# A change to a kernel

A Trainium2 kernel in raw Bass. Each change is traced through the code before it is run; then its result is given, and at the end why.

## The inputs

From the reference program:

~~~python
D_MODEL = 1024
BATCH = 1
SEQ = 512
DEPTH = 2
DEC_BATCH = 8
DEC_SEQ = 8
PAST_LEN = 2048
PAGE_SIZE = 128
N_MIXERS = 2
N_MLSTM = (DEPTH + 1) // 2
N_SWA = DEPTH // 2
MLSTM_HEADS = 4
MLSTM_DV = D_MODEL // MLSTM_HEADS
MLSTM_DK = MLSTM_DV // 2
MLSTM_CHUNK = 64
SWA_HEAD_DIM = 64
SWA_HEADS = D_MODEL // SWA_HEAD_DIM
SWA_KV_HEADS = 4
SWA_GROUP = SWA_HEADS // SWA_KV_HEADS
WINDOW = 128
ROT_DIM = SWA_HEAD_DIM // 4
ROPE_THETA = 500000.0
D_FF = 2816
CONV_W = 3
EPS = 1e-6
kernel_name = 'hybrid_mlstm_swa_convglu_step'
_drawn_inputs = setup_inputs
def setup_inputs(seed: int = 0) -> dict:
    key = jax.random.key(seed)
    ks = jax.random.split(key, 24)
    f32 = jnp.float32
    nrm = lambda k, shape, s: jax.random.normal(k, shape, f32) * s
    w_buf = min(WINDOW, PAST_LEN)
    mlstm_in_width = 2 * MLSTM_HEADS * MLSTM_DK + 2 * MLSTM_HEADS * MLSTM_DV + 2 * MLSTM_HEADS
    swa_in_width = (SWA_HEADS + 2 * SWA_KV_HEADS) * SWA_HEAD_DIM
    b_gates = jnp.concatenate([
        nrm(ks[0], (N_MLSTM, MLSTM_HEADS), 0.1),
        3.0 + nrm(ks[1], (N_MLSTM, MLSTM_HEADS), 0.1)], axis=-1)
    return {
        'x_prompt': nrm(ks[2], (BATCH, SEQ, D_MODEL), 1.0),
        'x_sample': nrm(ks[3], (DEC_BATCH, DEC_SEQ, D_MODEL), 1.0),
        'state_mlstm_C': nrm(ks[4], (N_MLSTM, DEC_BATCH, MLSTM_HEADS, MLSTM_DK, MLSTM_DV), 0.1),
        'state_mlstm_n': nrm(ks[5], (N_MLSTM, DEC_BATCH, MLSTM_HEADS, MLSTM_DK), 0.5),
        'state_mlstm_m': nrm(ks[6], (N_MLSTM, DEC_BATCH, MLSTM_HEADS), 1.0),
        'cache_swa_k': nrm(ks[7], (N_SWA, DEC_BATCH, w_buf, SWA_KV_HEADS, SWA_HEAD_DIM), 1.0),
        'cache_swa_v': nrm(ks[8], (N_SWA, DEC_BATCH, w_buf, SWA_KV_HEADS, SWA_HEAD_DIM), 1.0),
        'state_ffn_conv': nrm(ks[9], (DEPTH, DEC_BATCH, CONV_W - 1, D_FF), 1.0),
        'norm_mix': 1.0 + nrm(ks[10], (DEPTH, D_MODEL), 0.02),
        'norm_ffn': 1.0 + nrm(ks[11], (DEPTH, D_MODEL), 0.02),
        'w_mlstm_in': nrm(ks[12], (N_MLSTM, D_MODEL, mlstm_in_width), D_MODEL ** -0.5),
        'b_mlstm_gates': b_gates,
        'mlstm_head_norm': 1.0 + nrm(ks[13], (N_MLSTM, MLSTM_HEADS * MLSTM_DV), 0.02),
        'w_mlstm_out': nrm(ks[14], (N_MLSTM, MLSTM_HEADS * MLSTM_DV, D_MODEL), (MLSTM_HEADS * MLSTM_DV) ** -0.5),
        'w_swa_qkv': nrm(ks[15], (N_SWA, D_MODEL, swa_in_width), D_MODEL ** -0.5),
        'swa_q_norm': 1.0 + nrm(ks[16], (N_SWA, SWA_HEAD_DIM), 0.02),
        'swa_k_norm': 1.0 + nrm(ks[17], (N_SWA, SWA_HEAD_DIM), 0.02),
        'swa_sinks': nrm(ks[18], (N_SWA, SWA_HEADS), 0.5),
        'w_swa_out': nrm(ks[19], (N_SWA, SWA_HEADS * SWA_HEAD_DIM, D_MODEL), (SWA_HEADS * SWA_HEAD_DIM) ** -0.5),
        'w_ffn_up': nrm(ks[20], (DEPTH, D_MODEL, 2 * D_FF), D_MODEL ** -0.5),
        'ffn_conv_w': nrm(ks[21], (DEPTH, CONV_W, D_FF), CONV_W ** -0.5),
        'ffn_conv_b': nrm(ks[22], (DEPTH, D_FF), 0.02),
        'w_ffn_down': nrm(ks[23], (DEPTH, D_FF, D_MODEL), D_FF ** -0.5),
    }
def setup_inputs(seed=0):
    import zlib
    import numpy as np
    out = dict(_drawn_inputs(seed))
    spreads = {}
    factors = {'mlstm_head_norm': 4.544,
     'swa_q_norm': 8.0,
     'swa_k_norm': 2.834,
     'swa_sinks': 64.0,
     'ffn_conv_b': 4.068}
    for name, (base, spread) in spreads.items():
        noise = np.random.default_rng([zlib.crc32(name.encode()), seed]).standard_normal(out[name].shape)
        drawn = base * np.exp(spread * noise) if base else spread * noise
        out[name] = __import__('jax').numpy.asarray(drawn.astype(out[name].dtype))
    for name, factor in factors.items():
        out[name] = (out[name] * factor).astype(out[name].dtype)
    return out
~~~

## The kernel

This version passes the check below. Parts that the changes do not touch are left out, as marked.

~~~python
import concourse.bass as bass
from concourse import mybir
from contextlib import ExitStack
D = 1024
SEQ = 512
NB, TB = 8, 8
NS = NB * TB
T = SEQ + NS
HALF = T // 2
KD = D // 128
FF = 2816
KF = FF // 128
TT = 5
ROWS = [128, 128, 128, 128, NS]
MH, DK, DV = 4, 128, 256
AH, KVH, HD = 16, 4, 64
WIN = 128
# ... lines 18 to 21 left out
KEYS = WIN + NS
# ... lines 23 to 30 left out
for _name, _count in SEGS:
    SEG0[_name] = _n
    _n += _count
# ... lines 34 to 41 stand in the diff
    COFF[_name] = (_n, _n + _count)
# ... lines 43 to 48 stand in the diff
    ctx = ExitStack()
    with ctx:
        ctx.enter_context(nc.allow_non_contiguous_dma(reason="small state vectors"))
        def sb(name, shape, dt=f32, into=ctx):
            return into.enter_context(nc.sbuf_tensor(name, shape, dt))
# ... lines 54 to 59 left out
        hnH = sb("hnH", [128, KD, T], f16)
# ... lines 61 to 67 left out
        sqsum = sb("sqsum", [128, T])
        sq = sb("sq", [128, T])
        rstd = sb("rstd", [128, T])
        ntmp = sb("ntmp", [128, 2, T])
        def const(name, rows=128):
# ... lines 73 to 79 stand in the diff
        rowsD = sb("rowsD", [5, D], into=ph)
        sq8 = sb("sq8", [128, KD, T], into=ph)
        ph.close()
        ph = ExitStack()
        qT = sb("qT", [128, MH, T], into=ph)
        kT = sb("kT", [128, MH, T], into=ph)
        vM = sb("vM", [128, TT, MH * DV], into=ph)
        so = sb("so", [128, KD, T], into=ph)
        C0 = sb("C0", [128, 2, NB, DV], into=ph)
        Cp = sb("Cp", [128, 2, DV], into=ph)
# ... lines 90 to 92 left out
        n0T = sb("n0T", [128, 32], into=ph)
        R = sb("R", [4, 2 * SEQ + 3 * NS], into=ph)
        gcol = sb("gcol", [128, TT, 8], into=ph)
        kw = sb("kw", [128, 4, MH * DK], into=ph)
        kts = sb("kts", [NS, MH * DK], into=ph)
        early = ExitStack()
        gwS = sb("gwS", [128, KD, 64], into=early)
        gwH = sb("gwH", [128, KD, 64], f16, into=early)
        gwL = sb("gwL", [128, KD, 64], f16, into=early)
        FG = sb("FG", [4, T], into=early)
        GL = sb("GL", [4, T], into=early)
        GA2 = sb("GA2", [4, T], into=early)
        GM = sb("GM", [4, T], into=early)
# ... lines 106 to 125 stand in the diff
        qtok = sb("qtok", [128, TT, 3 * 512], into=ph)
        sqx = sb("sqx", [128, TT, 512], into=ph)
        qTT = sb("qTT", [128, 2, 4, SEQ], into=ph)
        qS = sb("qS", [128, 2, NB, 4 * TB], into=ph)
        kTT = sb("kTT", [128, 2, T], into=ph)
        Kc = sb("Kc", [128, NB, 256], into=ph)
# ... lines 132 to 142 left out
        ph = ExitStack()
# ... lines 144 to 150 left out
        ph = ExitStack()
        ytok = sb("ytok", [128, TT, D], into=ph)
        ph.close()
        PS = ctx.enter_context(nc.psum_tensor("PS", [128, 8, 512], f32))
# ... lines 155 to 158 left out
        dC, dX, dRows, dGate, dMisc = sem("dC"), sem("dX"), sem("dRows"), sem("dGate"), sem("dMisc")
# ... lines 160 to 167 left out
        def link(which, eng, ins):
            s = {"A": chA, "V": chV, "P": chP}[which]
            chains[which] += 1
            ins.then_inc(s, 1)
            eng.wait_ge(s, chains[which])
        nrm = [{s: sem(f"norm{i}_{s}") for s in ("ps", "rs", "tmp", "hi", "lo")} for i in range(4)]
        free = {s: sem(s + "_free") for s in ("qk", "v", "o", "mout", "qkv", "sout", "down0", "down1")}
        tile_done = {s: sem(s + "_tile_done") for s in ("v", "qkv")}
        gsem = {s: sem("gate_" + s) for s in ("w_hi", "w_lo", "ps", "in", "softplus", "scans", "rows", "tr", "cols", "m_out", "kt", "kw", "kts")}
        hsem = {s: sem("head_" + s) for s in ("s", "rows", "e1", "e1b", "dt", "e", "w", "kwm", "num", "cp", "cpi", "cs",
                                              "csi", "abs", "hs", "sq", "ss", "rs", "f", "hi", "lo", "ntr", "nin")}
        dC0 = [sem("dC0a"), sem("dC0b")]
        c_out = [sem("c_outa"), sem("c_outb")]
# ... lines 181 to 231 left out
        def pe_tm_seg(pe, name, chunks, ready=None):
            with pe.Fori(0, chunks) as c:
                for u in range(4):
                    num, slot, _ = unit(name, c, u)
                    pe.wait_ge(lo_ready, num + 1)
                    for tt in range(TT):
                        if u == 0:
                            pe.wait_ge(free[name], TT * c + tt + 1)
                        rows = ROWS[tt]
# ... lines 241 to 379 left out
        def dve_ffn(dve, L):
            up, down, f = f"up{L}", f"down{L}", ff[L]
            with dve.Fori(0, KF // 2) as i:
                for s in range(2):
# ... lines 384 to 390 left out
                    nc.vector.scalar_tensor_tensor(
                        out=acc[:, s, 0:CC], in0=G[:, s, 1:1 + CC], scalar=pff[:, t, 33 + 3 * L:34 + 3 * L],
                        in1=acc[:, s, 0:CC], op0=ALU.mult, op1=ALU.add).then_inc(f["conv"], 1)
# ... lines 394 to 424 left out
        def pool_ffn(pool, L):
# ... lines 426 to 428 left out
            with pool.Fori(0, KF // 2) as i:
                for s in range(2):
                    t = 2 * i + s
                    pool.wait_ge(f["conv"], t + 1)
                    nc.gpsimd.tensor_copy(
                        G[:, s, 2 + SEQ:GC].rearrange("p (b c) -> p b c", c=2 + TB)[:, :, 0:2],
                        pff[:, t, 16 * L:16 * L + 16].rearrange("p (b c) -> p b c", c=2)).then_inc(f["hist"], 1)
                    pool.wait_ge(f["gate"], t + 3)
                    nc.gpsimd.tensor_copy(convO[:, L, t, 0:2], G[:, s, SEQ:SEQ + 2])
                    nc.gpsimd.tensor_copy(
                        convO[:, L, t, 2:NCO].rearrange("p (b c) -> p b c", c=2),
# ... lines 440 to 445 stand in the diff
        ITEMS = [(n, j) for n in range(4) for j in range(KVH)] + [(-1, b) for b in range(NB)]
        NI = len(ITEMS)
# ... lines 448 to 474 left out
        def _(pe):
            pe.wait_ge(dC, 32)
            pe.wait_ge(dX, 16 * TT)
# ... lines 478 to 495 left out
            pe.wait_ge(gsem["w_lo"], 1)
            pe.wait_ge(nrm[0]["rs"], 1)
            for k in range(KD):
                pe.wait_ge(nrm[0]["lo"], k + 1)
                for a, b in THREE:
                    for hf in range(2):
                        m = nc.tensor.matmul(PS[0:64, 6 + hf, 0:HALF], (gwH, gwL)[a][:, k, :],
                                             (hnH, hnL)[b][:, k, HALF * hf:HALF * (hf + 1)],
                                             start=(k == 0 and (a, b) == THREE[0]),
                                             stop=(k == KD - 1 and (a, b) == THREE[2]))
            m.then_inc(gsem["ps"], 1)
            pe.wait_ge(par_in, 2)
            pe_fm_seg(pe, "qk", None, lambda u: pe.wait_ge(gsem["in"], 2) if u == 3 else None)
# ... lines 509 to 515 stand in the diff
                    nc.tensor.transpose(PS[0:r, 5, 8 * tt + 4 * j:8 * tt + 4 * j + 4],
                                        row[:, 128 * tt:128 * tt + r], ident[0:4, 0:4])
            nc.tensor.transpose(PS[:, 5, 64:96], n0r[:, :], ident[0:32, 0:32]).then_inc(gsem["tr"], 1)
            pe.wait_ge(free["qk"], 4 + 8)
            for tt in range(TT):
                if tt >= 2:
                    pe.wait_ge(gsem["kw"], tt - 1)
# ... lines 523 to 526 left out
                m.then_inc(gsem["kt"], 1)
            pe.wait_ge(free["v"], TT + 9)
            def o_banks(u):
                if u == 2:
                    pe.wait_ge(free["v"], TT + 10)
                    pe.wait_ge(gsem["cols"], 1)
# ... lines 533 to 542 stand in the diff
                for j, (bank, c0) in enumerate(((2, 0), (3, 0), (7, 192), (3, 384))):
                    n = SEQ - 128 * j
                    nc.tensor.matmul(PS[:, bank, c0:c0 + n], kT[:, h, 128 * j:128 * (j + 1)],
                                     qT[:, h, 128 * j:SEQ], start=True, stop=True)
# ... lines 547 to 575 stand in the diff
                for hf in range(2):
                    for e in range(2):
                        m = nc.tensor.matmul(PS[:, 4 + hf, 0:HALF], ones, ntmp[:, e, HALF * hf:HALF * (hf + 1)],
# ... lines 579 to 597 stand in the diff
                        for g in range(2):
                            b = 4 * g + 2 * rnd + i
                            m = nc.tensor.matmul(PS[:, banks[g], 256 * i:256 * (i + 1)],
                                                 kwm[32 * g:32 * (g + 1), b, :],
                                                 vM[32 * g:32 * (g + 1), 4, 256 * h:256 * (h + 1)],
                                                 start=True, stop=True)
# ... lines 604 to 614 stand in the diff
                      lambda u: pe.wait_ge(hsem["nin"], 1) if u == 3 else None)
            pe_norm(pe, 1, res["mout"][1], KD)
            pe.wait_ge(nrm[1]["rs"], 1)
            pe_ffn(pe, 0)
            pe_norm(pe, 2, res["down0"][1], KD)
            pe_tm_seg(pe, "qkv", 3, lambda k: pe.wait_ge(nrm[2]["lo"], k + 1))
            pe.wait_ge(nrm[2]["rs"], 1)
            pe.wait_ge(free["qkv"], TT * 4)
# ... lines 623 to 651 left out
            def scores(x):
# ... lines 653 to 656 left out
                if n >= 0:
                    J, p = divmod(j, 2)
                    lo = 0 if n else 128
# ... lines 660 to 669 left out
                else:
                    b = j
                    nc.tensor.matmul(PS[:, b0, 0:KEYS], ident16[:, :],
                                     mask16[:, 256 + KEYS * b:256 + KEYS * (b + 1)], start=True, stop=False,
                                     skip_group_check=True)
                    for kv in range(KVH):
# ... lines 676 to 679 left out
                        m = nc.tensor.matmul(PS[32 * kv:32 * kv + 32, b0, WIN:KEYS], q,
                                             kTT[64 * p:64 * p + 64, J, SEQ:T], start=False, stop=True,
                                             skip_group_check=True)
# ... lines 683 to 740 left out
            pe.wait_ge(nrm[3]["rs"], 1)
# ... lines 742 to 753 left out
        def _(act):
            for s in ("qk", "o"):
                act.sem_inc(free[s], 4)
            act.sem_inc(free["qkv"], TT)
            for L in range(2):
                act.sem_inc(ff[L]["gate"], 2)
            for tt in (0, 2, 4):
                act.wait_ge(x_tr, tt + 1)
                r = ROWS[tt]
                nc.scalar.activation(xT[:, :, 128 * tt:128 * tt + r],
                                     PS[:, 2 * (tt % 4):2 * (tt % 4) + 2, :].rearrange("p a (k t) -> p (a k) t", t=128)
                                     [:, :, 0:r], ACT.Copy).then_inc(xA, 1)
# ... lines 766 to 777 left out
            act.wait_ge(dGate, 16 * 3)
            act.wait_ge(gsem["w_hi"], 1)
# ... lines 780 to 786 stand in the diff
                                 scale=1.0 / WSCALE).then_inc(gsem["in"], 1)
            act.wait_ge(gsem["in"], 2)
            link("A", act, nc.scalar.activation(GL[:, :], FG[:, :], ACT.Abs))
            link("A", act, nc.scalar.activation(GL[:, :], GL[:, :], ACT.Exp, scale=-1.0))
            nc.scalar.activation(GL[:, :], GL[:, :], ACT.Ln, bias=ones[0:4, 0:1]).then_inc(gsem["softplus"], 1)
# ... lines 792 to 798 left out
            act.wait_ge(gsem["scans"], 1)
# ... lines 800 to 803 left out
            nc.scalar.activation(WS[:, SEQ:T], WS[:, SEQ:T], ACT.Exp).then_inc(gsem["rows"], 1)
            act.preload_act_table(ACT.Sigmoid)
            act_splits(act, "v", 2)
            act.wait_ge(gsem["cols"], 1)
            for j in range(4):
                act.wait_ge(gsem["kt"], j + 1)
# ... lines 810 to 812 left out
                m.then_inc(gsem["kw"], 1)
            act.wait_ge(gsem["kt"], TT)
            nc.scalar.activation(kts[:, :], PS[0:NS, 6, :], ACT.Copy).then_inc(gsem["kts"], 1)
            with act.Fori(0, 2) as i:
                for u in range(4):
                    n = unit("o", i, u)
                    act.wait_ge(unit_used, n[0] + 1)
# ... lines 820 to 852 stand in the diff
                nc.scalar.activation(rstd[:, :], rstd[:, :], ACT.Exp, scale=-0.5).then_inc(hsem["rs"], 1)
                for e, hs in enumerate((hsA, hsB)):
                    act.wait_ge(hsem["f"], 2 * h + e + 1)
                    nc.scalar.activation(hnH[:, 2 * h + e, :], hs[:, :], ACT.Copy).then_inc(hsem["hi"], 1)
            act.wait_ge(hsem["ntr"], 1)
            nc.scalar.activation(nrow[:, :], PS[0:36, 7, 0:DK], ACT.Copy).then_inc(hsem["nin"], 1)
# ... lines 859 to 862 left out
            def rms(c):
                act.wait_ge(asem["rss"], c + 1)
                link("A", act, nc.scalar.activation(rss[:, :, :], rss[:, :, :], ACT.Ln, bias=eps, scale=1.0 / HD))
                nc.scalar.activation(rss[:, :, :], rss[:, :, :], ACT.Exp, scale=-0.5).then_inc(asem["rs"], 1)
            act.wait_ge(asem["cz"], 1)
            for c in range(3):
# ... lines 869 to 872 left out
                for tt in range(TT):
# ... lines 874 to 878 left out
                    nc.scalar.activation(dst, src, ACT.Copy, scale=1.0 / WSCALE).then_inc(free["qkv"], 1)
                split_act(act, ahead(unit("qkv", c, 3)))
            rms(2)
            for g in range(0, NTR, 2):
                tr_evac(act, lambda o, i: nc.scalar.activation(o, i, ACT.Copy), g, asem["trA"])
            def exps(x):
# ... lines 885 to 887 left out
                if n >= 0:
                    lo = 0 if n else 128
# ... lines 890 to 895 left out
                else:
                    nc.scalar.activation(P[:, x % 2, 0:KEYS], PS[:, 2 * (x % 2), 0:KEYS], ACT.Exp,
                                         bias=s[:, 2, 0:1], scale=HD ** -0.5, accum_out=s[:, 4, 0:1])
                    w = 1
                nc.scalar.activation(s[:, 5, 0:w], s[:, 3, 0:w], ACT.Exp).then_inc(asem["e"], 1)
# ... lines 901 to 906 left out
            for x in range(NI):
                n, j = ITEMS[x]
                act.wait_ge(asem["t"], x + 1)
                if n != 0:
                    if x:
                        act.wait_ge(asem["o"], x)
                    if n > 0:
                        nc.scalar.activation(PT[:, 0, :], PS[:, 4, :], ACT.Copy).then_inc(asem["ptA"], 1)
# ... lines 915 to 926 left out
            for tt in (0, 2, 4):
                act.wait_ge(ytr, tt + 1)
                r = ROWS[tt]
                nc.scalar.activation(ytok[0:r, tt, :].rearrange("p (a b) -> p a b", a=2),
                                     PS[0:r, 2 * (tt % 4):2 * (tt % 4) + 2, :], ACT.Copy).then_inc(yA, 1)
        @block.vector
        def _(dve):
            dve.sem_inc(free["v"], TT)
# ... lines 935 to 941 left out
            dve.wait_ge(dC, 32)
            nc.vector.tensor_copy(ident16[:, :], ident)
            nc.vector.tensor_copy(mask16[:, :], masks).then_inc(masks_in, 1)
# ... lines 945 to 954 left out
            dve.wait_ge(gsem["w_hi"], 2)
            nc.vector.scalar_tensor_tensor(out=gwL[:, :, :], in0=gwS[:, :, :], scalar=WSCALE, in1=gwH[:, :, :],
                                           op0=ALU.mult, op1=ALU.subtract).then_inc(gsem["w_lo"], 1)
            dve.wait_ge(par_in, 2)
            dve_norm(dve, 0, 0)
# ... lines 960 to 977 stand in the diff
            nc.vector.tensor_scalar(R[:, 2 * SEQ:2 * SEQ + NS], GM[:, SEQ:T], -1.0, None, ALU.mult)
            nc.vector.tensor_tensor(samples(R[:, 2 * SEQ + 2 * NS:]), m0.to_broadcast([4, NB, TB]),
                                    samples(GM[:, SEQ:T]), ALU.subtract)
            nc.vector.tensor_tensor(samples(WS[:, SEQ:T]), samples(LI[:, SEQ:T]),
                                    samples(GM[:, SEQ:T])[:, :, TB - 1:TB].to_broadcast([4, NB, TB]),
                                    ALU.subtract).then_inc(gsem["scans"], 1)
# ... lines 984 to 986 left out
            for c in range(2):
                for u in range(3):
                    split_dve(dve, ahead(unit("v", c, u)))
                for tt in range(TT):
                    tm_done(dve, "v", c, tt)
                    nc.vector.tensor_scalar(vM[0:ROWS[tt], tt, 512 * c:512 * (c + 1)], PS[0:ROWS[tt], tt, :],
                                            1.0 / WSCALE, None, ALU.mult).then_inc(free["v"], 1)
                split_dve(dve, ahead(unit("v", c, 3)))
            dve.wait_ge(gsem["tr"], 1)
            nc.vector.tensor_copy(gcol[:, 0:4, :].rearrange("p a b -> p (a b)"), PS[:, 5, 0:32])
            nc.vector.tensor_copy(gcol[0:NS, 4, :], PS[0:NS, 5, 32:40])
            nc.vector.tensor_copy(n0T[:, :], PS[:, 5, 64:96]).then_inc(gsem["cols"], 1)
            dve.wait_ge(gsem["cols"], 1)
            with dve.Fori(0, 2) as i:
# ... lines 1001 to 1049 stand in the diff
                                                                  scalar=pd[:, 2 * h + e, 4:5], in1=rstd[:, :],
                                                                  op0=ALU.mult, op1=ALU.mult))
                    nc.vector.tensor_tensor(hs[:, :], hs[:, :], so[:, 2 * h + e, :], ALU.mult).then_inc(hsem["f"], 1)
                for e, hs in enumerate((hsA, hsB)):
# ... lines 1054 to 1077 stand in the diff
            dve_norm(dve, 2, 1)
            def norm_rope(c, last):
                nh = 8 if c < 2 else 4
# ... lines 1081 to 1084 left out
                dve.wait_ge(free["qkv"], TT * (c + 2))
                link("V", dve, nc_.tensor_tensor(s, x, x, ALU.mult))
# ... lines 1087 to 1089 left out
                dve.wait_ge(asem["rs"], c + 1)
# ... lines 1091 to 1100 left out
                for tt in range(TT):
                    lo, hi = x4[tt][:, :, 0:8], x4[tt][:, :, 8:16]
                    cs, sn = (const(t)[:, 8 * tt:8 * tt + 8].unsqueeze(1).to_broadcast([128, nh, 8])
# ... lines 1104 to 1107 left out
                for tt in range(TT):
                    lo, hi = x4[tt][:, :, 0:8], x4[tt][:, :, 8:16]
# ... lines 1110 to 1116 left out
            dve.wait_ge(asem["kz"], 16 * TB)
# ... lines 1118 to 1127 left out
            def maxima(x):
# ... lines 1129 to 1131 left out
                if n >= 0:
                    lo, w = (0 if n else 128), 4
# ... lines 1134 to 1138 left out
                link("V", dve, nc.vector.tensor_reduce(mx, src, AX.X, ALU.max))
                link("V", dve, nc.vector.scalar_tensor_tensor(out=s[:, 1, 0:w], in0=s[:, 0, 0:w], scalar=HD ** -0.5,
                                                              in1=sink, op0=ALU.mult, op1=ALU.max))
                nc.vector.tensor_scalar(s[:, 2, 0:w], s[:, 1, 0:w], -1.0, None, ALU.mult)
                nc.vector.tensor_tensor(s[:, 3, 0:w], sink, s[:, 1, 0:w], ALU.subtract).then_inc(asem["m"], 1)
            def normalise(x):
# ... lines 1145 to 1148 left out
                link("V", dve, nc.vector.tensor_tensor(s[:, 4, 0:w], s[:, 4, 0:w], s[:, 5, 0:w], ALU.add))
                link("V", dve, nc.vector.reciprocal(s[:, 4, 0:w], s[:, 4, 0:w]))
                if n >= 0:
                    lo = 0 if n else 128
# ... lines 1153 to 1188 left out
        def _(sp):
            def load(n, src, cols=1024):
                num, slot, _turn = n
                if not (isinstance(num, int) and num < RING):
                    sp.wait_ge(lo_ready, num - (RING - 1))
                sp.dma_start(stage[:, slot, 0:cols].rearrange("p (k c) -> p k c", k=src.shape[1]), src) \
                    .then_inc(staged[slot], 16)
# ... lines 1196 to 1230 left out
        def _(pool):
            def load(dst, src, s):
                pool.dma_start(dst, src).then_inc(s, 16)
# ... lines 1234 to 1237 left out
                    outs[0] += 1
                pool.dma_start(dst, src).then_inc(s, 16)
            for tt in range(4):
# ... lines 1241 to 1247 stand in the diff
            load(rowsF[0:32, :], I["state_ffn_conv"].rearrange("l b r c -> (l b r) c"), dRows)
            pool.dma_start(rowsF[32:38, :], I["ffn_conv_w"].rearrange("l j c -> (l j) c")).then_inc(dGate, 16)
            pool.dma_start(rowsF[38:40, :], I["ffn_conv_b"]).then_inc(dRows, 16)
            nc.gpsimd.memset(gwS[:, :, :], 0.0).then_inc(gsem["w_hi"], 1)
            pool.wait_ge(gsem["w_hi"], 1)
            win = I["w_mlstm_in"][0].rearrange("(k p) c -> p k c", p=128)
            g0 = 2 * MH * DK + 2 * MH * DV
            load(gwS[:, :, 0:4], win[:, :, g0:g0 + 4], dGate)
# ... lines 1256 to 1261 stand in the diff
            load_c(0)
            load_c(1)
            for name in ("k", "v"):
                store(O["sample_" + name][0, :, 0:WIN - TB], I["cache_swa_" + name][0, :, TB:WIN])
            pool.wait_ge(gsem["rows"], 1)
            store(O["prompt_m"].rearrange("a b h -> h (a b)"), GB[:, SEQ - 1:SEQ], gsem["m_out"])
            store(O["sample_m"][0].rearrange("b h -> h b"),
                  GB[:, SEQ:T].rearrange("p (b t) -> p b t", t=TB)[:, :, TB - 1], gsem["m_out"])
            for h in range(MH):
                pool.wait_ge(hsem["csi"], 2 * h + 2)
                store(O["sample_C"][0, :, h].rearrange("b d e -> d b e"), C0[:, h % 2, :, :], c_out[h % 2])
                store(O["prompt_C"][0, 0, h], Cp[:, h % 2, :], c_out[h % 2])
                if h + 2 < MH:
                    pool.wait_ge(c_out[h % 2], 32 * (h // 2 + 1))
# ... lines 1276 to 1279 left out
            pool.wait_ge(gsem["m_out"], 32)
            pool.wait_ge(c_out[0], 64)
            pool.wait_ge(c_out[1], 64)
            pool.wait_ge(out_done, 16 * outs[0])
            pool.wait_ge(nrm[1]["lo"], 1)
# ... lines 1285 to 1292 left out
            for t in range(TB):
                load(sinkr[t:128:TB, :], I["swa_sinks"].rearrange("a h -> h a"), asem["kz"])
            pool.wait_ge(asem["rope"], 3)
            pool.wait_ge(free["qkv"], TT * 4)
# ... lines 1297 to 1302 left out
            pool.wait_ge(nrm[3]["lo"], 1)
# ... lines 1304 to 1315 left out
def constants():
    import numpy as np
    c = np.zeros((128, NCONST), np.float32)
    def put(name, a, rows=128):
        lo, hi = COFF[name]
# ... lines 1321 to 1362 left out
def kernel(**inputs):
# ... lines 1364 to 1370 left out
    I = {n: nc.dram_tensor("in_" + n, a.shape, f32, kind="ExternalInput").ap() for n, a in arrays.items()}
# ... lines 1372 to 1375 left out
~~~

## The check

Each version is built for the chip and then run in the instruction-level simulator with its race detector on. The run must end, and the outputs must be finite and agree with the reference within bounds. A version can fail by a data race, a semaphore race, a deadlock, NaN or inf, wrong values, a read of memory that it has not written, or a refusal by the build. The simulator fills memory that was never written with NaN and refuses most reads of bytes that still belong to an earlier tile.

## Change 1, to the kernel above

~~~diff
--- before.py
+++ after.py
@@ -34,8 +34,9 @@
 UNITS = _n
 DOWN_K = [6, 6, 5, 5]
 CONST = [("ident", 128), ("ones", 128), ("sel", 4 * 128), ("cmask", 128), ("bmask", NS), ("blk", NB),
-         ("cos", TT * 8), ("sin", TT * 8), ("keep", T), ("drop", T), ("eps", 1),
-         ("pmask", 256), ("smask", NB * KEYS)]
+         ("cos", TT * 8), ("sin", TT * 8), ("eps", 1),
+         ("pmask", 256), ("smask", NB * KEYS),
+         ("keep", T), ("drop", T)]
 COFF = {}
 _n = 0
 for _name, _count in CONST:
@@ -43,6 +44,7 @@
     _n += _count
 NCONST = _n
 NKEPT = COFF["pmask"][0]
+NMASK = COFF["keep"][0] - NKEPT
 def build(nc, I, O):
     f32, f16, bf16 = mybir.dt.float32, mybir.dt.float16, mybir.dt.bfloat16
     ALU, ACT, AX = mybir.AluOpType, mybir.ActivationFunctionType, mybir.AxisListType
@@ -73,7 +75,7 @@
             a, b = COFF[name]
             return C[0:rows, a:b]
         ident, ones, eps = const("ident"), const("ones"), const("eps")
-        masks = hnH[:, :, :].rearrange("p k t -> p (k t)").bitcast(f32)[:, 0:NCONST - NKEPT]
+        masks = hnH[:, :, :].rearrange("p k t -> p (k t)").bitcast(f32)[:, 0:NMASK]
         ph = ExitStack()
         xtok = sb("xtok", [128, TT, D], into=ph)
         rowsF = sb("rowsF", [40, FF], into=ph)
@@ -106,20 +108,20 @@
         LI = sb("LI", [4, T], into=early)
         GB = sb("GB", [4, T], into=early)
         WS = sb("WS", [4, T], into=early)
+        scanm = sb("scanm", [4, 2 * T], into=early)
         early.close()
-        wbuf = sb("wbuf", [128, 1280 + NS], into=ph)
-        dtmp = sb("dtmp", [128, 4 * 128 + NS], into=ph)
+        wbuf = sb("wbuf", [128, 2, 1280 + NS], into=ph)
         kwm = sb("kwm", [NS, NB, DK], into=ph)
         wsm = sb("wsm", [NS, NB], into=ph)
-        wis = sb("wis", [128, 2 * NS], into=ph)
-        e1b = sb("e1b", [128, SEQ], into=ph)
-        qs = sb("qs", [128, NS], into=ph)
-        nqp = sb("nqp", [128, NS], into=ph)
+        wis = sb("wis", [128, 2, 2 * NS], into=ph)
+        e1b = sb("e1b", [128, 2, SEQ], into=ph)
+        qs = sb("qs", [128, 2, NS], into=ph)
+        nqp = sb("nqp", [128, 2, NS], into=ph)
         dec = sb("dec", [128, NB], into=ph)
         nmul = sb("nmul", [128, NB], into=ph)
         nnew = sb("nnew", [128, 36], into=ph)
         nrow = sb("nrow", [36, DK], into=ph)
-        hsA = sb("hsA", [128, T], into=ph)
+        hsA = sqsum
         hsB = sb("hsB", [128, T], into=ph)
         ph.close()
         ph = ExitStack()
@@ -440,6 +442,8 @@
                         G[:, s, 2 + SEQ:GC].rearrange("p (b c) -> p b c", c=2 + TB)[:, :, TB:TB + 2]) \
                         .then_inc(f["tail"], 1)
                     pool.wait_ge(f["tail"], t + 1)
+        wcol = [0, 512, 896, 1152]
+        MEMORY_BANKS = ((0, 2), (3, 7))
         TRANSPOSES = [("cache", i) for i in range(4)] + [("q", (c, tt)) for c in range(2) for tt in range(TT)] \
             + [("k", tt) for tt in range(TT)]
         NTR = len(TRANSPOSES)
@@ -509,7 +513,7 @@
             pe.wait_ge(free["qk"], 4 + 7)
             pe_tm_seg(pe, "v", 2)
             pe.wait_ge(gsem["rows"], 1)
-            pe.wait_ge(dMisc, 16 * 3)
+            pe.wait_ge(dMisc, 16 * 4)
             for tt in range(TT):
                 r = ROWS[tt]
                 for j, row in enumerate((LI, WS)):
@@ -533,10 +537,13 @@
                 if u == 3:
                     pe.wait_ge(gsem["kts"], 1)
             pe_fm_seg(pe, "o", None, o_banks)
-            wcol = [0, 512, 896, 1152]
             def head_scores(h):
                 if h == 0:
                     pe.wait_ge(free["o"], 4 + 8)
+                else:
+                    pe.wait_ge(hsem["w"], h)
+                if h >= 2:
+                    pe.wait_ge(hsem["csi"], 2 * h - 2)
                 sel = const("sel", 4)[:, 128 * h:128 * (h + 1)]
                 nc.tensor.matmul(PS[:, 0, :], sel, R[:, 0:SEQ], start=True, stop=True)
                 nc.tensor.matmul(PS[:, 7, 0:3 * NS], sel, R[:, 2 * SEQ:], start=True, stop=True)
@@ -547,29 +554,33 @@
                 nc.tensor.matmul(PS[0:NS, 7, 448:512], kT[:, h, SEQ:T], qT[:, h, SEQ:T],
                                  start=True, stop=True).then_inc(hsem["s"], 1)
                 if h:
-                    pe.wait_ge(hsem["hs"], h)
+                    pe.wait_ge(hsem["e1b"], h)
+                if h >= 2:
+                    pe.wait_ge(hsem["hs"], h - 1)
                 nc.tensor.matmul(PS[:, 1, :], sel, R[:, SEQ:2 * SEQ], start=True, stop=True).then_inc(hsem["e1"], 1)
             def head_sums(h):
+                w = wbuf[:, h % 2]
                 pe.wait_ge(hsem["w"], h + 1)
                 if h:
-                    pe.wait_ge(hsem["csi"], 2 * h)
+                    pe.wait_ge(hsem["rs"], h)
+                    pe.wait_ge(hsem["hs"], h)
                 for bank in (4, 5, 6):
                     for j in range(4):
                         lhs = ones if bank == 6 else vM[:, j, 256 * h + 128 * (bank - 4):][:, 0:128]
-                        nc.tensor.matmul(PS[:, bank, 128 * j:SEQ], lhs, wbuf[:, wcol[j]:wcol[j] + SEQ - 128 * j],
+                        nc.tensor.matmul(PS[:, bank, 128 * j:SEQ], lhs, w[:, wcol[j]:wcol[j] + SEQ - 128 * j],
                                          start=(j == 0), stop=(j == 3), skip_group_check=True)
                 pe.wait_ge(dC0[h % 2], 16 * (h // 2 + 1))
-                pe.wait_ge(hsem["e1b"], h + 1)
+                pe.wait_ge(hsem["e1b"], min(h + 2, MH))
                 for e in range(2):
                     nc.tensor.matmul(PS[:, 1, NS * e:NS * (e + 1)], vM[0:NS, 4, 256 * h + 128 * e:][:, 0:128],
-                                     wbuf[0:NS, 1280:1280 + NS], start=True, stop=False, skip_group_check=True)
+                                     w[0:NS, 1280:1280 + NS], start=True, stop=False, skip_group_check=True)
                     for b in range(NB):
                         nc.tensor.matmul(PS[:, 1, NS * e + TB * b:NS * e + TB * (b + 1)],
-                                         C0[:, h % 2, b, 128 * e:128 * (e + 1)], qs[:, TB * b:TB * (b + 1)],
+                                         C0[:, h % 2, b, 128 * e:128 * (e + 1)], qs[:, h % 2, TB * b:TB * (b + 1)],
                                          start=False, stop=(b == NB - 1), skip_group_check=True)
-                nc.tensor.matmul(PS[:, 1, 2 * NS:3 * NS], ones[0:NS, :], wbuf[0:NS, 1280:1280 + NS],
+                nc.tensor.matmul(PS[:, 1, 2 * NS:3 * NS], ones[0:NS, :], w[0:NS, 1280:1280 + NS],
                                  start=True, stop=False, skip_group_check=True)
-                nc.tensor.matmul(PS[:, 1, 2 * NS:3 * NS], ones, nqp[:, :], start=False, stop=True,
+                nc.tensor.matmul(PS[:, 1, 2 * NS:3 * NS], ones, nqp[:, h % 2, :], start=False, stop=True,
                                  skip_group_check=True).then_inc(hsem["num"], 1)
             def head_norm(h):
                 pe.wait_ge(hsem["sq"], 2 * h + 2)
@@ -579,19 +590,18 @@
                                              start=(e == 0), stop=(e == 1))
                 m.then_inc(hsem["ss"], 1)
             def head_memory(h):
+                if h + 1 < MH:
+                    pe.wait_ge(hsem["w"], h + 2)
                 for j in range(4):
-                    nc.tensor.matmul(PS[:, 6, 0:DV], kw[:, j, 128 * h:128 * (h + 1)],
+                    nc.tensor.matmul(PS[:, 7, 0:DV], kw[:, j, 128 * h:128 * (h + 1)],
                                      vM[:, j, 256 * h:256 * (h + 1)], start=(j == 0), stop=(j == 3))
                 for j in range(4):
-                    nc.tensor.matmul(PS[:, 6, 256:257], kw[:, j, 128 * h:128 * (h + 1)], ones[:, 0:1],
+                    nc.tensor.matmul(PS[:, 7, 256:257], kw[:, j, 128 * h:128 * (h + 1)], ones[:, 0:1],
                                      start=(j == 0), stop=(j == 3))
                 pe.wait_ge(hsem["kwm"], h + 1)
-                nc.tensor.matmul(PS[:, 6, 257:257 + NB], kts[:, 128 * h:128 * (h + 1)], wsm[:, :],
+                nc.tensor.matmul(PS[:, 7, 257:257 + NB], kts[:, 128 * h:128 * (h + 1)], wsm[:, :],
                                  start=True, stop=True).then_inc(hsem["cp"], 1)
-                if h + 1 < MH:
-                    pe.wait_ge(hsem["e1b"], h + 2)
-                pe.wait_ge(hsem["rs"], h + 1)
-                for rnd, banks in enumerate(((1, 4), (5, 6))):
+                for rnd, banks in enumerate(MEMORY_BANKS):
                     if rnd == 1:
                         pe.wait_ge(hsem["cpi"], h + 1)
                     for i in range(2):
@@ -604,11 +614,11 @@
                     m.then_inc(hsem["cs"], 1)
             head_scores(0)
             for h in range(MH):
-                head_sums(h)
                 if h + 1 < MH:
                     head_scores(h + 1)
+                head_sums(h)
+                head_memory(h)
                 head_norm(h)
-                head_memory(h)
             pe.wait_ge(hsem["csi"], 2 * MH)
             nc.tensor.transpose(PS[0:36, 7, 0:DK], nnew[:, :], ident).then_inc(hsem["ntr"], 1)
             pe_fm_seg(pe, "mout", lambda k: pe.wait_ge(hsem["lo"], k + 1),
@@ -780,7 +790,7 @@
             nc.scalar.activation(gwH[:, :, :], gwS[:, :, :], ACT.Copy, scale=WSCALE).then_inc(gsem["w_hi"], 1)
             act_norm(act, 0)
             act.wait_ge(gsem["ps"], 1)
-            act.wait_ge(dMisc, 16 * 3)
+            act.wait_ge(dMisc, 16 * 4)
             nc.scalar.activation(halves(LI[:, :]), PS[0:4, 6:8, 0:HALF], ACT.Identity, bias=gb[:, 0:1],
                                  scale=1.0 / WSCALE).then_inc(gsem["in"], 1)
             nc.scalar.activation(halves(FG[:, :]), PS[32:36, 6:8, 0:HALF], ACT.Identity, bias=gb[:, 1:2],
@@ -820,33 +830,31 @@
                     nc.scalar.activation(halves(so[:, 4 * i + u, :]), pair(u), ACT.Sigmoid, scale=1.0 / WSCALE) \
                         .then_inc(free["o"], 1)
                     split_act(act, ahead(n))
-            wcol = [0, 512, 896, 1152]
             act.preload_act_table_set("natural_log_exp_and_others")
             def head_exps(h):
+                w = wbuf[:, h % 2]
                 act.wait_ge(hsem["dt"], h + 1)
                 for j in range(4):
                     a = gcol[:, j, h:h + 1]
-                    nc.scalar.activation(wbuf[:, wcol[j]:wcol[j] + 128], dtmp[:, 128 * j:128 * (j + 1)],
-                                         ACT.Exp, bias=a)
+                    nc.scalar.activation(w[:, wcol[j]:wcol[j] + 128], w[:, wcol[j]:wcol[j] + 128], ACT.Exp, bias=a)
                     if j < 3:
-                        nc.scalar.activation(wbuf[:, wcol[j] + 128:wcol[j] + SEQ - 128 * j],
+                        nc.scalar.activation(w[:, wcol[j] + 128:wcol[j] + SEQ - 128 * j],
                                              PS[:, 0, 128 * (j + 1):SEQ], ACT.Exp, bias=a)
-                nc.scalar.activation(wbuf[0:NS, 1280:1280 + NS], dtmp[0:NS, 512:512 + NS], ACT.Exp,
+                nc.scalar.activation(w[0:NS, 1280:1280 + NS], w[0:NS, 1280:1280 + NS], ACT.Exp,
                                      bias=gcol[0:NS, 4, h:h + 1]).then_inc(hsem["e"], 1)
                 act.wait_ge(hsem["e1"], h + 1)
-                nc.scalar.activation(e1b[:, :], PS[:, 1, :], ACT.Copy).then_inc(hsem["e1b"], 1)
-            wcol = [0, 512, 896, 1152]
+                nc.scalar.activation(e1b[:, h % 2, :], PS[:, 1, :], ACT.Copy).then_inc(hsem["e1b"], 1)
             act.wait_ge(gsem["m_out"], 32)
             head_exps(0)
             for h in range(MH):
+                if h + 1 < MH:
+                    head_exps(h + 1)
                 act.wait_ge(hsem["num"], h + 1)
                 nc.scalar.activation(sq[:, 0:SEQ], PS[:, 6, :], ACT.Abs)
                 nc.scalar.activation(sq[:, SEQ:T], PS[:, 1, 2 * NS:3 * NS], ACT.Abs).then_inc(hsem["abs"], 1)
                 act.wait_ge(hsem["hs"], h + 1)
                 nc.scalar.activation(ntmp[:, 0, :], hsA[:, :], ACT.Square).then_inc(hsem["sq"], 1)
                 nc.scalar.activation(ntmp[:, 1, :], hsB[:, :], ACT.Square).then_inc(hsem["sq"], 1)
-                if h + 1 < MH:
-                    head_exps(h + 1)
                 act.wait_ge(hsem["ss"], h + 1)
                 link("A", act, nc.scalar.activation(halves(rstd[:, :]), PS[:, 4:6, 0:HALF], ACT.Ln, bias=eps,
                                                     scale=1.0 / DV))
@@ -960,18 +968,18 @@
             dve.wait_ge(gsem["softplus"], 1)
             link("V", dve, nc.vector.scalar_tensor_tensor(out=GL[:, :], in0=FG[:, :], scalar=0.0, in1=GL[:, :],
                                                           op0=ALU.min, op1=ALU.subtract))
-            link("V", dve, nc.vector.tensor_tensor_scan(GB[:, :], const("keep", 4), GL[:, :], 0.0,
+            dve.wait_ge(dMisc, 16 * 4)
+            link("V", dve, nc.vector.tensor_tensor_scan(GB[:, :], scanm[:, 0:T], GL[:, :], 0.0,
                                                         ALU.mult, ALU.add))
             link("V", dve, nc.vector.tensor_tensor(LI[:, :], LI[:, :], GB[:, :], ALU.subtract))
             link("V", dve, nc.vector.tensor_copy(GA2[:, :], LI[:, :]))
-            dve.wait_ge(dMisc, 16 * 3)
             def samples(a):
                 return a.rearrange("p (b t) -> p b t", t=TB)
             m0 = m0T[:, :].unsqueeze(2)
             nc.vector.tensor_scalar(GA2[:, 0:1], LI[:, 0:1], 0.0, None, ALU.max)
             link("V", dve, nc.vector.tensor_tensor(samples(GA2[:, SEQ:T])[:, :, 0:1], samples(LI[:, SEQ:T])[:, :, 0:1],
                                                    m0, ALU.max))
-            link("V", dve, nc.vector.tensor_tensor_scan(GM[:, :], const("drop", 4), GA2[:, :], 0.0,
+            link("V", dve, nc.vector.tensor_tensor_scan(GM[:, :], scanm[:, T:2 * T], GA2[:, :], 0.0,
                                                         ALU.add, ALU.max))
             nc.vector.tensor_tensor(GB[:, :], GB[:, :], GM[:, :], ALU.add)
             nc.vector.tensor_scalar(R[:, 0:SEQ], GM[:, 0:SEQ], -1.0, None, ALU.mult)
@@ -1001,49 +1009,67 @@
                 for u in range(4):
                     split_dve(dve, ahead(unit("o", i, u)))
             def head_weights(h):
+                w, rows = wbuf[:, h % 2], wis[:, h % 2]
                 dve.wait_ge(hsem["s"], h + 1)
+                if h >= 2:
+                    dve.wait_ge(hsem["hs"], h - 1)
                 n0h = n0T[:, :].rearrange("p (b h) -> p b h", h=MH)[:, :, h:h + 1]
-                nc.vector.tensor_tensor(dtmp[:, 0:512].rearrange("p (j t) -> p j t", t=128),
-                                        PS[:, 0, :].rearrange("p (j t) -> p j t", t=128),
-                                        const("cmask").unsqueeze(1).to_broadcast([128, 4, 128]), ALU.add)
-                nc.vector.tensor_tensor(dtmp[0:NS, 512:512 + NS], PS[0:NS, 7, 0:NS], const("bmask", NS), ALU.add) \
+                for j in range(4):
+                    nc.vector.tensor_tensor(w[:, wcol[j]:wcol[j] + 128], PS[:, 0, 128 * j:128 * (j + 1)],
+                                            const("cmask"), ALU.add)
+                nc.vector.tensor_tensor(w[0:NS, 1280:1280 + NS], PS[0:NS, 7, 0:NS], const("bmask", NS), ALU.add) \
                     .then_inc(hsem["dt"], 1)
-                link("V", dve, nc.vector.tensor_copy(wis[:, :], PS[:, 7, NS:3 * NS]))
-                link("V", dve, nc.vector.tensor_tensor(qs[:, :], qT[:, h, SEQ:T], wis[:, NS:2 * NS], ALU.mult))
-                nc.vector.tensor_tensor(samples(nqp[:, :]), samples(qs[:, :]), n0h.to_broadcast([128, NB, TB]), ALU.mult)
+                link("V", dve, nc.vector.tensor_copy(rows, PS[:, 7, NS:3 * NS]))
+                link("V", dve, nc.vector.tensor_tensor(qs[:, h % 2, :], qT[:, h, SEQ:T], rows[:, NS:2 * NS], ALU.mult))
+                nc.vector.tensor_tensor(samples(nqp[:, h % 2, :]), samples(qs[:, h % 2, :]),
+                                        n0h.to_broadcast([128, NB, TB]), ALU.mult)
                 dve.wait_ge(hsem["e"], h + 1)
-                nc.vector.tensor_tensor(wbuf[:, 0:512], wbuf[:, 0:512], PS[:, 2, :], ALU.mult)
-                nc.vector.tensor_tensor(wbuf[:, 512:896], wbuf[:, 512:896], PS[:, 3, 0:384], ALU.mult)
-                nc.vector.tensor_tensor(wbuf[:, 896:1152], wbuf[:, 896:1152], PS[:, 7, 192:448], ALU.mult)
-                nc.vector.tensor_tensor(wbuf[:, 1152:1280], wbuf[:, 1152:1280], PS[:, 3, 384:512], ALU.mult)
-                nc.vector.tensor_tensor(wbuf[0:NS, 1280:1280 + NS], wbuf[0:NS, 1280:1280 + NS],
+                nc.vector.tensor_tensor(w[:, 0:512], w[:, 0:512], PS[:, 2, :], ALU.mult)
+                nc.vector.tensor_tensor(w[:, 512:896], w[:, 512:896], PS[:, 3, 0:384], ALU.mult)
+                nc.vector.tensor_tensor(w[:, 896:1152], w[:, 896:1152], PS[:, 7, 192:448], ALU.mult)
+                nc.vector.tensor_tensor(w[:, 1152:1280], w[:, 1152:1280], PS[:, 3, 384:512], ALU.mult)
+                nc.vector.tensor_tensor(w[0:NS, 1280:1280 + NS], w[0:NS, 1280:1280 + NS],
                                         PS[0:NS, 7, 448:512], ALU.mult).then_inc(hsem["w"], 1)
             def head_keys(h):
                 if h:
                     dve.wait_ge(hsem["csi"], 2 * h)
-                link("V", dve, nc.vector.tensor_copy(dec[:, :].unsqueeze(2), samples(wis[:, NS:2 * NS])[:, :, TB - 1:TB]))
+                link("V", dve, nc.vector.tensor_copy(dec[:, :].unsqueeze(2),
+                                                     samples(wis[:, h % 2, NS:2 * NS])[:, :, TB - 1:TB]))
                 link("V", dve, nc.vector.tensor_scalar(wsm[:, :], const("blk", NS), gcol[0:NS, 4, 4 + h:5 + h], None,
                                                        ALU.mult))
                 nc.vector.tensor_tensor(kwm[:, :, :], kts[:, 128 * h:128 * (h + 1)].unsqueeze(1).to_broadcast([NS, NB, DK]),
                                         wsm[:, :].unsqueeze(2).to_broadcast([NS, NB, DK]), ALU.mult) \
                     .then_inc(hsem["kwm"], 1)
-            dve.wait_ge(gsem["m_out"], 32)
-            dve.wait_ge(gsem["kts"], 1)
-            head_weights(0)
-            for h in range(MH):
-                head_keys(h)
+            def head_outputs(h):
                 dve.wait_ge(hsem["abs"], h + 1)
                 dve.wait_ge(hsem["e1b"], h + 1)
-                nc.vector.tensor_tensor(sq[:, 0:SEQ], sq[:, 0:SEQ], e1b[:, :], ALU.max)
-                link("V", dve, nc.vector.tensor_tensor(sq[:, SEQ:T], sq[:, SEQ:T], wis[:, 0:NS], ALU.max))
+                nc.vector.tensor_tensor(sq[:, 0:SEQ], sq[:, 0:SEQ], e1b[:, h % 2, :], ALU.max)
+                link("V", dve, nc.vector.tensor_tensor(sq[:, SEQ:T], sq[:, SEQ:T], wis[:, h % 2, 0:NS], ALU.max))
                 link("V", dve, nc.vector.reciprocal(rstd[:, :], sq[:, :]))
                 for e, hs in enumerate((hsA, hsB)):
                     nc.vector.tensor_tensor(hs[:, 0:SEQ], rstd[:, 0:SEQ], PS[:, 4 + e, :], ALU.mult)
                     m = nc.vector.tensor_tensor(hs[:, SEQ:T], rstd[:, SEQ:T], PS[:, 1, NS * e:NS * (e + 1)], ALU.mult)
                 m.then_inc(hsem["hs"], 1)
-                dve.wait_ge(hsem["hs"], h + 1)
-                if h + 1 < MH:
-                    head_weights(h + 1)
+            def head_new_memory(h):
+                dve.wait_ge(hsem["cp"], h + 1)
+                if h >= 2:
+                    dve.wait_ge(c_out[h % 2], 32 * (h // 2))
+                n0h = n0T[:, :].rearrange("p (b h) -> p b h", h=MH)[:, :, h]
+                nc.vector.tensor_copy(Cp[:, h % 2, :], PS[:, 7, 0:DV])
+                nc.vector.tensor_copy(nnew[:, h:h + 1], PS[:, 7, 256:257])
+                link("V", dve, nc.vector.tensor_tensor(nmul[:, :], n0h, dec[:, :], ALU.mult))
+                nc.vector.tensor_tensor(nnew[:, 4:36].rearrange("p (b h) -> p b h", h=MH)[:, :, h], nmul[:, :],
+                                        PS[:, 7, 257:257 + NB], ALU.add).then_inc(hsem["cpi"], 1)
+            def head_new_memories(h, rnd):
+                dve.wait_ge(hsem["cs"], 2 * h + rnd + 1)
+                for i in range(2):
+                    for g in range(2):
+                        b = 4 * g + 2 * rnd + i
+                        m = nc.vector.scalar_tensor_tensor(
+                            out=C0[:, h % 2, b, :], in0=C0[:, h % 2, b, :], scalar=dec[:, b:b + 1],
+                            in1=PS[:, MEMORY_BANKS[rnd][g], 256 * i:256 * (i + 1)], op0=ALU.mult, op1=ALU.add)
+                m.then_inc(hsem["csi"], 1)
+            def head_gate(h):
                 dve.wait_ge(hsem["rs"], h + 1)
                 for e, hs in enumerate((hsA, hsB)):
                     link("V", dve, nc.vector.scalar_tensor_tensor(out=hs[:, :], in0=hs[:, :],
@@ -1054,24 +1080,18 @@
                     dve.wait_ge(hsem["hi"], 2 * h + e + 1)
                     nc.vector.tensor_tensor(hnL[:, 2 * h + e, :], hs[:, :], hnH[:, 2 * h + e, :],
                                             ALU.subtract).then_inc(hsem["lo"], 1)
-                dve.wait_ge(hsem["cp"], h + 1)
-                if h >= 2:
-                    dve.wait_ge(c_out[h % 2], 32 * (h // 2))
-                n0h = n0T[:, :].rearrange("p (b h) -> p b h", h=MH)[:, :, h]
-                nc.vector.tensor_copy(Cp[:, h % 2, :], PS[:, 6, 0:DV])
-                nc.vector.tensor_copy(nnew[:, h:h + 1], PS[:, 6, 256:257])
-                link("V", dve, nc.vector.tensor_tensor(nmul[:, :], n0h, dec[:, :], ALU.mult))
-                nc.vector.tensor_tensor(nnew[:, 4:36].rearrange("p (b h) -> p b h", h=MH)[:, :, h], nmul[:, :],
-                                        PS[:, 6, 257:257 + NB], ALU.add).then_inc(hsem["cpi"], 1)
-                for rnd, banks in enumerate(((1, 4), (5, 6))):
-                    dve.wait_ge(hsem["cs"], 2 * h + rnd + 1)
-                    for i in range(2):
-                        for g in range(2):
-                            b = 4 * g + 2 * rnd + i
-                            m = nc.vector.scalar_tensor_tensor(
-                                out=C0[:, h % 2, b, :], in0=C0[:, h % 2, b, :], scalar=dec[:, b:b + 1],
-                                in1=PS[:, banks[g], 256 * i:256 * (i + 1)], op0=ALU.mult, op1=ALU.add)
-                    m.then_inc(hsem["csi"], 1)
+            dve.wait_ge(gsem["m_out"], 32)
+            dve.wait_ge(gsem["kts"], 1)
+            head_weights(0)
+            for h in range(MH):
+                if h + 1 < MH:
+                    head_weights(h + 1)
+                head_keys(h)
+                head_outputs(h)
+                head_new_memory(h)
+                head_new_memories(h, 0)
+                head_new_memories(h, 1)
+                head_gate(h)
             dve_fm_res(dve, "mout")
             dve_norm(dve, 1, 2)
             dve_ffn(dve, 0)
@@ -1241,7 +1261,7 @@
                 load(xtok[:, tt, :], I["x_prompt"][0, 128 * tt:128 * (tt + 1), :], dX)
             load(xtok[0:NS, 4, :], I["x_sample"].rearrange("b t d -> (b t) d"), dX)
             load(C[:, :], I["const"][:, 0:NKEPT], dC)
-            load(masks, I["const"][:, NKEPT:NCONST], dC)
+            load(masks, I["const"][:, NKEPT:NKEPT + NMASK], dC)
             load(rowsD[0:2, :], I["norm_mix"], dRows)
             load(rowsD[2:4, :], I["norm_ffn"], dRows)
             load(rowsD[4:5, :], I["mlstm_head_norm"], dRows)
@@ -1256,6 +1276,7 @@
             load(gwS[:, :, 32:36], win[:, :, g0 + 4:g0 + 8], dGate)
             load(gb[:, :], I["b_mlstm_gates"][0].rearrange("(g h) -> h g", g=2), dMisc)
             load(m0T[:, :], I["state_mlstm_m"][0].rearrange("b h -> h b"), dMisc)
+            load(scanm[:, :], I["const"][0:4, NKEPT + NMASK:NCONST], dMisc)
             load(n0r[:, :], I["state_mlstm_n"][0].rearrange("b h d -> (b h) d"), dMisc)
             def load_c(h):
                 load(C0[:, h % 2, :, :], I["state_mlstm_C"][0, :, h].rearrange("b d e -> d b e"), dC0[h % 2])
~~~

### Trace

1. Hunks in order.
 - CONST: `keep`, `drop` move to the end; `NKEPT` falls by 2T = 1152 columns; `NMASK` = 256 + NB*KEYS; `masks` narrows to it.
 - Buffers: `scanm` [4, 2T] joins `early`; `wbuf`, `wis`, `e1b`, `qs`, `nqp` gain a parity index; `dtmp` goes; `hsA` becomes `sqsum`.
 - `wcol` and `MEMORY_BANKS = ((0, 2), (3, 7))` move to the build's scope.
 - dMisc waits go from 48 to 64 on PE, ACT and DVE.
 - PE: `head_scores` gains waits on w, csi, hs; `head_sums` trades its csi wait for rs and hs; `head_memory` moves to bank 7 and the new pairs; the loop order changes.
 - ACT: exps are done in place in `wbuf`; `head_exps(h + 1)` moves to the head of the trip.
 - DVE: scans read `scanm`; the head work is split into functions and reordered, with the gate last.
 - Pool: the mask load is narrowed; one `scanm` load is added on dMisc.

2. Constants. `load(C[:, :], I["const"][:, 0:NKEPT], dC)` then `load(masks, ...NKEPT:NKEPT + NMASK...)`, then `I["const"][0:4, NKEPT + NMASK:NCONST]` is 1152 columns, equal to 2T. `scanm[:, 0:T]` is keep and `scanm[:, T:2 * T]` is drop, in CONST order. The DMA is on dMisc, and DVE waits 64 before the first scan. The dMisc loads are gb, m0T, scanm, n0r: four, and 64 demands all of them. The shape of `mask16` is on a left-out line, so its match with the narrowed `masks` is not settled by print.

3. Space. Growth is wbuf +5376, wis +512, e1b +2048, qs +256, nqp +256; savings are dtmp 2304 and hsA 2304, giving +3840 bytes in the buffers after `early`. `C` is sized by left-out lines, but if it is NKEPT wide it saves 4608. `scanm` shares bytes with later buffers, yet DVE writes `wbuf` only after `dve.wait_ge(gsem["m_out"], 32)`, which follows the scans. No total can be formed.

4. Start-up of the pipeline: can it deadlock? PE scores(0) raises s=1, e1=1. DVE weights(0) raises dt=1; ACT exps(0) raises e=1, e1b=1; DVE raises w=1. PE scores(1) waits w>=1 and raises s=2, then waits e1b>=1 and raises e1=2. DVE weights(1) and ACT exps(1) follow before either engine needs head 0's sums. PE sums(0) waits e1b>=2, which exps(1) gives. num=1 lets ACT take abs; DVE keys(0) gives kwm=1, then outputs(0) gives hs=1. PE memory(0) waits w>=2, kwm>=1, cpi>=1; cpi follows outputs(0), which needs only num and abs. norm(0) waits sq>=2, which needs hs=1. DVE gate(0) waits rs=1, from norm(0). The cycle does not close.

5. Middle trip h=1. PE scores(2) waits w>=2 and `csi >= 2`, which is both rounds of head 0. DVE reaches that before gate(0), and PE has already issued norm(0). weights(2) waits s>=3 and `hs >= 1`. Last trip h=3: no scores; sums(3) waits w>=4, rs>=3, hs>=3, e1b>=4, all raised in trip 2. No hang.

6. Bank 1. scores(2)'s R matmul overwrites head 0's sample sums; `hsem["hs"], h - 1` is 1, after DVE's read, and ACT's abs read precedes hs through `abs`. sums(h) overwrites the e1 row of head h+1 only after e1b>=h+2. For h=3, hs>=3 and e1b>=4 cover both readers. Bank 1 is ordered.

7. Banks 4, 5, 6. sums(h) waits `rs >= h`; rs is on the Exp that `link` placed after the Ln reading banks 4 and 5. `hs >= h` covers DVE's reads and, through abs, ACT's read of bank 6. norm(h) overwrites 4 and 5 after sq, which ACT gives after hs. Closed.

8. SBUF parity buffers. weights(h) rewrites `wbuf[:, h % 2]`, `qs`, `nqp` last read by sums(h-2); hs>=h-1 implies num>=h-1. `e1b[:, h % 2]` is rewritten by exps(h) after ACT's own wait for hs of head h-2. `hsA`, `hsB` are rewritten by outputs(h+1) after gate(h), which waits `hi`. `kwm`, `wsm`, `dec` are guarded by csi>=2h in keys(h). `ntmp` is reread only after ss. These close.

9. Banks 0, 2, 3, 7 in `head_memory`. For h=0..2 the `w >= h + 2` wait covers ACT's bank 0 read (w follows e) and DVE's score reads. Who orders memory(h)'s first write to bank 7 against the previous head's round 1 read of bank 7, `in1=PS[:, MEMORY_BANKS[rnd][g], 256 * i:256 * (i + 1)]` with rnd=1, g=1? For h=1, scores(2) on PE waited csi>=2. For h=2, scores(3) waited csi>=4. For h=3 there is no scores(4), so the csi>=6 wait has no printed counterpart before the first write.

10. That case followed out. memory(3) skips `if h + 1 < MH`. Its first eight matmuls, into `PS[:, 7, 0:DV]` and `PS[:, 7, 256:257]`, come before `pe.wait_ge(hsem["kwm"], h + 1)`. That kwm=4 wait would imply csi>=6 through keys(3), but it is too late. Earlier PE waits:
 - w>=4: weights(3), run before keys(2).
 - hs>=3: outputs(2), before new_memories(2, ·).
 - rs>=3: ACT after ss=3 from norm(2); ACT's inputs there are num, hs, ss, e1, dt.
 - cpi>=3: raised by new_memory(2), before the C updates.
 - dC0[1]>=32: load of head 3 after head 1's store, so csi>=4 only.
 - e1b>=4: exps(3), early in ACT's trip 2.
 None contains csi=6. DVE's new_memories(2, 1) reads bank 7 columns 0:512 and then raises csi=6; PE writes columns 0:257 of the same bank with nothing ordering the two. Gate(2) stands after it on DVE, but PE takes nothing from f or lo here.

11. Does elapsed time order it? PE runs norm(2), waits for ACT, and runs sums(3) first, so DVE may be done in practice; that is no ordering. The Trainium skill's PSUM page asks for semaphore guarding by bank and quadrant, and says that a TensorE write with a VectorE read on one bank is a collision. The removed line `pe.wait_ge(hsem["csi"], 2 * h)` in head_sums gave this order at h=3. Bank 3 and banks 0 and 2 at h=3 come after kwm=4, so only the bank 7 sums are exposed.

12. Tail. The transpose into bank 7 waits csi>=8. The mout segment's use of banks 4 and 5 after rs=4 rests on left-out lines; its k-th input waits lo>=k+1.

13. Weighing: arithmetic, space and progress show no printed fault. The certain one is the unordered pair of step 10: head 3's bank 7 matmuls against DVE's read of bank 7 for head 2's second round. It is absent from the order on every schedule, so a race detector is expected to name it, ahead of any wrong value.

Verdict before the run: it fails with a data race (chance of passing: 8 in 100).

### Result

The version failed with a data race.

~~~text
PsumBankConflict: PSUM bank conflict (core 0): PE WRITE(PS) and the earlier DVE READ(PS) both use PSUM bank 7, partitions 0-31, and nothing orders them: the earlier instruction is DVE instruction #205 and engine PE is only synchronized with DVE instructions through #197.
Prior Instruction I-5882 : DVE TensorScalarPtr out=[dt.float32@C0_set+1792:[[4096, 128], [1, 256]]] in=[dt.float32@C0_set+1792:[[4096, 128], [1, 256]], dt.float32@dec_set+7:[[8, 128], [1, 1]], dt.float32@PS_set+3840:[[4096, 128], [1, 256]]] op0=AluOpType.mult reverse0=False op1=AluOpType.add reverse1=False apply_transpose=False is_tensor_scalar_addr=False is_scalar_tensor_tensor=True is_tensor_tensor_scan=False negate_second_output=False  update:S[head_csi]++1
Current Instruction I-1097 :  PE Matmult out=[dt.float32@PS_set+3584:[[4096, 128], [1, 256]]] in=[dt.float32@vM_set+768:[[5120, 128], [1, 256]], dt.float32@kw_set+384:[[2048, 128], [1, 128]]] start_tensor_calc=True stop_tensor_calc=False tile_size=(128, 128) tile_position=(0, 0) 
~~~

## Trying a fix

Step 10 found this fault. PE I-1097 is memory(3): kw offset 384 = 128*3, PS offset 3584 = bank 7. DVE #205 is new_memories(2, 1) with b=7: C0 1792, dec 7, PS 3840. The cpi>=3 wait fits #197, eight updates earlier. The csi>=6 order is missing.

~~~diff
--- before.py
+++ after.py
@@ -593,4 +593,6 @@
                 if h + 1 < MH:
                     pe.wait_ge(hsem["w"], h + 2)
+                else:
+                    pe.wait_ge(hsem["csi"], 2 * h)
                 for j in range(4):
                     nc.tensor.matmul(PS[:, 7, 0:DV], kw[:, j, 128 * h:128 * (h + 1)],
~~~

At h=3 PE now waits csi>=6 before the first write to bank 7, after both update rounds of head 2; scores(2) and scores(3) already cover heads 1 and 2. DVE reaches csi=6 without memory(3), so no cycle forms, and csi=7 needs PE's later cs. No space changes. The remaining risk is the tail: mout may reuse banks 4 and 5 on left-out lines, and the old rs wait in head_memory is gone. Chance of passing: 85 in 100.

The patched version failed with a data race.

~~~text
RaceCondition: Single-core race (core 0)
WRITE(sqsum) without proper synchronization with prior op READ(sqsum) which is DVE instruction #238, but this WRITE is only synchronized with DVE instructions through #237.
Prior Instruction I-5937 : DVE TensorTensor wait:S[head_hi]>=7 out=[dt.float16@hnL_set+3456:[[4608, 128], [1, 576]]] in=[dt.float32@sqsum_set:[[576, 128], [1, 576]], dt.float16@hnH_set+3456:[[4608, 128], [1, 576]]] op=AluOpType.subtract  update:S[head_lo]++1
Current Instruction I-5940 : DVE Memset out=[dt.float32@sqsum_set:[[576, 128], [1, 576]]] mode=Const constant=0  update:S[dve_chain]++1
~~~

### A second try, on top of the first

The run shows that the first cause was right: the bank 7 conflict is gone, and a second fault that it hid now shows. DVE I-5937 (#238) is the subtract of gate(3) with e=0: hnL offset 3456 = 6*576, `hi` 7. It reads `hs[:, :]` of hsA and raises lo to 7. DVE I-5940 then clears sqsum, synchronized only through #237. The line `hsA = sqsum` made these the same bytes, and placing `head_gate` last in the trip removed the memory waits and chains that stood between the subtracts and the next norm. The memset most likely stands in the left-out body of `dve_fm_res` or at the start of `dve_norm`. The repair must make DVE wait for lo>=8 = 2*MH before `dve_fm_res`, ahead of either place. Inside the loop, keys(h+1) chains already separate the subtracts of head h from outputs(h+1).

~~~diff
--- before.py
+++ after.py
@@ -1095,4 +1095,5 @@
                 head_new_memories(h, 1)
                 head_gate(h)
+            dve.wait_ge(hsem["lo"], 2 * MH)
             dve_fm_res(dve, "mout")
             dve_norm(dve, 1, 2)
~~~

Both subtracts of gate(3) raise lo before this wait, so lo reaches 8 without any later work, and no increment of lo follows it. The clear of sqsum is then ordered after the reads of hsA and hsB. No count elsewhere and no space changes. ACT's reads of hsA are covered by the hi and rs waits. What remains is mout's reuse of banks 4 and 5 on left-out lines, which likely follows its lo waits. Chance of passing: 88 in 100.

The patched version passed the check.

The passing run confirms that both named orders now exist and that the wait added on each engine brings no deadlock; the patched version was not run on a chip. It cures both faults. The DVE wait orders a little more than the pair that raced: it also waits for the subtract that reads hsB, and it stands before all of `dve_fm_res`. "The repair must make DVE wait for lo>=8" is false: the subtract that reads hsA raises lo to 7, so lo>=7 would do. The memset's place was guessed from left-out lines.

## Why change 1 failed

The Trainium skill's PSUM page gives the first rule: guard by bank and quadrant, even for disjoint columns. Before the change, `pe.wait_ge(hsem["csi"], 2 * h)` in `head_sums` did so. That page measures raised errors and mostly wrong reads when such accesses coincide. Whether they coincide here was not run; `head_sums(3)` comes between, so DVE has likely finished.

The second rule is the race detector's, as its message shows: a DVE write to bytes that an earlier DVE instruction reads needs an order by a wait or an explicit drain, not queue place alone. Whether a chip would clear `sqsum` before that read has finished was not run. Before, `hsA` was its own buffer.

The trace in hindsight. The forecast was right, and steps 9 and 10 decided it: "there is no scores(4)", and none of the earlier PE waits contains csi=6.

The trace missed the second fault. Step 1 names `hsA` becoming `sqsum`, but step 8 follows the buffer only inside the loop and ends "These close"; the next user of `sqsum` after gate(3) was never asked for. Its reason there, that gate(h) waits `hi`, is also incomplete: `hi` orders ACT's read of hsA, not DVE's own later subtract. The chains in keys(h+1) order that one.

Steps 1 and 2 are false on the masks: "`masks` narrows to it", "the mask load is narrowed" and "the narrowed `masks`". Before, `NCONST - NKEPT` was 256 + NB*KEYS; now `NMASK` is 256 + 8·192 = 1792, the same. That removes the step 2 doubt about a changed `mask16` width.

Step 8 is false in "`ntmp` is reread only after ss": PE reads it before ss, and ACT rewrites it after.

Step 1 is also false in "`head_scores` gains waits on w, csi, hs": it already waited for hs >= h, which the change loosens to h - 1, and the waits it gains are w, csi and e1b.

Step 4's "which needs only num and abs" leaves out outputs(0)'s wait for e1b >= 1, and cpi also needs cp; neither closes a cycle.

Step 3 on space and step 12 on the mout banks rest partly on left-out lines; the patched version passed with both as they stand.

To carry over. When software pipelining moves a PSUM bank's guard into the next iteration's prologue, check the last iteration, which has no prologue to supply that wait. When a buffer becomes an alias of another, check also the other name's next use after the loop.
